# A change to a kernel

A Trainium2 kernel in raw Bass. Each change is traced through the code before it is run; then its result is given, and at the end why.

## The inputs

From the reference program:

~~~python
D_MODEL = 1024
BATCH = 1
SEQ = 512
DEPTH = 2
DEC_BATCH = 1
DEC_SEQ = 32
PAST_LEN = 1024
CHUNK = 64
KEY_BLOCK = 16
N_AB = (DEPTH + 1) // 2
N_C = DEPTH // 2
D_A = D_MODEL
P_A = 64
H_A = D_A // P_A
N_A = 128
G_A = 2
CONV_K = 4
CONV_DIM_A = D_A + 2 * G_A * N_A
H_B = 4
DK_B = D_MODEL // 2 // H_B
DV_B = D_MODEL // H_B
GLA_LOWRANK = 16
GLA_GATE_NORM = 16.0
HGRN_EXPAND = 128
H_C = D_MODEL // HGRN_EXPAND
DK_C = HGRN_EXPAND
DV_C = D_MODEL // H_C
D_C = H_C * DK_C
D_FF = 2816
EPS = 1e-6
TINY = 1e-30
IN_AB = D_A + CONV_DIM_A + H_A + 2 * H_B * DK_B + 2 * H_B * DV_B + GLA_LOWRANK
IN_C = 2 * D_C + 2 * H_C * DV_C
F32 = jnp.float32
kernel_name = 'hybrid_ssd_gla_hgrn2_macaron_stream'
~~~

The reference program's inputs, by name, type and shape:

~~~text
x_prompt: float32 [1, 512, 1024]
x_sample: float32 [1, 32, 1024]
state_ssm: float32 [1, 1, 16, 64, 128]
state_conv: float32 [1, 1, 3, 1536]
state_gla: float32 [1, 1, 4, 128, 256]
state_hgrn: float32 [1, 1, 8, 128, 128]
norm_ffn1: float32 [2, 1024]
ffn1_w_gu: float32 [2, 1024, 5632]
ffn1_w_down: float32 [2, 2816, 1024]
norm_mix: float32 [2, 1024]
ab_w_in: float32 [1, 1024, 5664]
ssm_conv_w: float32 [1, 4, 1536]
ssm_conv_b: float32 [1, 1536]
ssm_dt_bias: float32 [1, 16]
ssm_a_log: float32 [1, 16]
ssm_d: float32 [1, 16]
ssm_norm_w: float32 [1, 1024]
gla_w_gk: float32 [1, 16, 512]
gla_b_gk: float32 [1, 512]
gla_norm_w: float32 [1, 256]
ab_w_out: float32 [1, 2048, 1024]
c_w_in: float32 [1, 1024, 4096]
hgrn_lb_logits: float32 [1, 1024]
hgrn_norm_w: float32 [1, 128]
c_w_out: float32 [1, 1024, 1024]
norm_ffn2: float32 [2, 1024]
ffn2_w_gu: float32 [2, 1024, 5632]
ffn2_w_down: float32 [2, 2816, 1024]
norm_final: float32 [1024]
~~~

## The kernel

This version passes the check below. Parts that the changes do not touch are left out, as marked.

~~~python
from contextlib import ExitStack
import concourse.bass as bass
from concourse import mybir
F = mybir.dt.float32
FR = mybir.dt.float32r
I32 = mybir.dt.int32
ALU = mybir.AluOpType
ACT = mybir.ActivationFunctionType
ds = bass.ds
P = 128
D = 1024
KT = D // P
TP, TS = 512, 32
T = TP + TS
HT = T // 2
FRONT = 288
REST = T - FRONT
CH = 128
NC = TP // CH
TPAD = TP + CH
FF = 2816
FT = FF // P
GROUPS = [(0, 8), (8, 6), (14, 8)]
PLAIN = 4
PAIRS = FT - PLAIN
# ... lines 26 to 31 left out
CREDIT = 4
# ... lines 33 to 37 left out
NV = 143
# ... lines 39 to 45 left out
def dense_plan():
# ... lines 47 to 50 left out
    def ffn(tag):
        phase(f"{tag}_up", 2 * PLAIN, KT)
        for g, (_, nf) in enumerate(GROUPS):
            phase(f"{tag}_down{g}", KT, nf)
# ... lines 55 to 72 left out
def build(nc, a, o):
    phases, unit_rows = dense_plan()
    plan = {name: (u, n, k) for name, u, n, k in phases}
    with ExitStack() as ctx:
        def sem(name):
            return ctx.enter_context(nc.semaphore(name))
        def at(name, shape, offset, dt=F):
            return nc.alloc_sbuf_tensor_at(name, [P] + list(shape), dt, offset=offset)
# ... lines 81 to 91 left out
        V = at("V", [2, 4, 4 * P], w[0])
# ... lines 93 to 97 left out
        HSS = at("HSS", [D], w[0])
# ... lines 99 to 104 left out
        vec = place("vec", [NV], w)
        cst = place("cst", [36], w)
# ... lines 107 to 110 left out
        nvec = place("nvec", [48], w)
        free = w[0]
        w = [free]
# ... lines 114 to 120 left out
        w = [free]
        AB = place("AB", [2, 8, T], w, FR)
        AH, AL = AB[:, 0], AB[:, 1]
        late = w[0] + 2 * 7 * 4 * P * 4 - 9 * HT * 4
        WH, WL, WS = {}, {}, {}
        for b in (1, 0):
# ... lines 127 to 132 stand in the diff
        TG = place("TG", [2, T], w)
        AV = place("AV", [T], w)
        UR = place("UR", [HT], w)
        RT = place("RT", [T], w)
        US = place("US", [2, HT], w)
        YRS = place("YRS", [NC + 1], w)
# ... lines 139 to 145 stand in the diff
        w = [free]
        DTG = place("DTG", [T], w)
        WGK = place("WGK", [512], w)
# ... lines 149 to 152 left out
        DTK = at("DTK", [7, NC + 1, HA], yh_at)
        ROWS = at("ROWS", [T], yh_at + T * 4)
        SQY = at("SQY", [2, T], yh_at + 4 * T * 4)
        yl_at = yh_at + KT * T * 4
        Y = at("Y", [KT, T], yl_at)
        BC = place("BC", [4, T], w)
        XX = place("XX", [2, T], w)
# ... lines 160 to 165 left out
        HIO = at("HIO", [KT, P], h0_at)
# ... lines 167 to 207 left out
        ON = place("ON", [KT, T], w)
        GG = place("GG", [2, T], w)
        GOB = at("GOB", [2, KT, T], GM["xl_at"], FR)
        GOH, GOL = GOB[:, 0], GOB[:, 1]
        assert GM["qw_at"] == GM["xl_at"] + KT * T * 4
        w = [free]
# ... lines 214 to 216 left out
        PD = ctx.enter_context(nc.psum_tensor("PD", [P, 4, 512], F))
        PM = ctx.enter_context(nc.psum_tensor("PM", [P, 4, 512], F))
        cum_rows = nc.dram_tensor("cum_rows", (HA, T), F, kind="Internal").ap()
# ... lines 220 to 225 left out
        def bank(s, which):
            if s % 2 == 0:
                return {"sum": PM[:, 0, 0:HT], "front": PM[:, 2, 0:HT], "rear": PM[:, 3, 0:HT]}[which]
            b = 2 * (1 - plan[FFNS[s // PAIRS][0] + "_down0"][0] % 2)
            return {"sum": PM[:, 1, 0:HT], "front": PD[:, b, 0:HT], "rear": PD[:, b + 1, 0:HT]}[which]
        def groups(f):
            out = []
            for g, (f0, nf) in enumerate(GROUPS):
                out.append((g, nf, [PAIRS * f + t - PLAIN for t in range(f0, f0 + nf) if t >= PLAIN]))
            return out
# ... lines 236 to 242 stand in the diff
        def part_at(s, part):
            order = ("plain", "diff", "sum") if first_two(s) else ("diff", "plain", "sum")
            return 3 * s + order.index(part) + 1
        def slot_of(s):
            t = PLAIN + s % PAIRS
            return t - max(f0 for f0, _ in GROUPS if f0 <= t)
        product_at = {}
        for f in range(len(FFNS)):
            for _, _, ss in groups(f):
                turns = [(ss[0], p) for p in (1, 5, 6, 2, 7)]
                for s in ss:
# ... lines 254 to 260 stand in the diff
            return s - 1 if s % PAIRS >= 2 else s - s % PAIRS
        def two(x):
            return x.rearrange("p (s t) -> p s t", s=2)
        def tile(x, m):
            return x[:, ds(m, 1), :].rearrange("p a t -> p (a t)")
        names = """hi_ready lo_ready unit_done pair_read consts_made early_psum early_vec x_psum h_ready
# ... lines 267 to 274 left out
            pair_high pair_low pair_sums product_done pair_copied c22_made parts_high parts_made""".split()
        S = {n: sem(n) for n in names}
        raw_landed = [sem(f"raw_landed{s}") for s in range(4)]
        x_landed = [sem(f"x_landed{s}") for s in range(5)]
        pair_landed = [sem(f"pair_landed{b}") for b in range(2)]
        y_stored = sem("y_stored")
        passed = {e: sem(f"waits_passed_{e}") for e in ("sp", "pe")}
        engines = {"sp": nc.sync, "act": nc.scalar, "dve": nc.vector, "pe": nc.tensor, "pool": nc.gpsimd}
# ... lines 283 to 289 left out
        def loop(e, lo, hi, body):
# ... lines 291 to 297 left out
        def _(sp):
# ... lines 299 to 309 left out
            def first_loads():
                xp = a["x_prompt"].rearrange("b (c t) d -> t (b c) d", t=CH)
                gu = a["ffn1_w_gu"][0].rearrange("(k p) n -> p k n", p=P)
                def part(q):
                    sp.dma_start(xin[:, 0:NC, 2 * P * q:2 * P * q + 2 * P], xp[:, :, 2 * P * q:2 * P * q + 2 * P]).then_inc(x_landed[q], 16)
                def weight(b):
                    c = (b % 2) * FF + b // 2 * P
                    load(b, b, gu[:, :, c:c + P], KT).then_inc(raw_landed[b], 16)
# ... lines 318 to 334 left out
                weight(2)
                weight(3)
            def ffn(f, gu, down, start=0):
# ... lines 338 to 363 stand in the diff
            wy = a["ab_w_out"][0][0:D, :].rearrange("(k p) n -> p k n", p=P)
            wo = a["ab_w_out"][0][D:2 * D, :].rearrange("(k p) n -> p k n", p=P)
            cin = a["c_w_in"][0].rearrange("(k p) n -> p k n", p=P)
            cout = a["c_w_out"][0].rearrange("(k p) n -> p k n", p=P)
            first_loads()
            ffn(0, a["ffn1_w_gu"][0], a["ffn1_w_down"][0], 1)
# ... lines 370 to 415 left out
            for n, (dst, src) in enumerate(((o["ssm_p"], HIO), (o["ssm_s"], HSIO))):
                sp.wait_ge(S["hout_copied"], n + 1)
                for e in range(2):
                    sp.dma_start(dst.rearrange(ssm, e=2)[e * PA:(e + 1) * PA], src[e * PA:(e + 1) * PA, :, :]).then_inc(S["hout_stored"], 16)
# ... lines 420 to 439 left out
            for k, c in enumerate((0, 1, 2, NC)):
                sp.wait_ge(S["y_scaled"], k + 1)
                dst = o["y_p"][0, c * CH:(c + 1) * CH, :] if c < NC else o["y_s"][0]
                sp.dma_start(dst, yout[0:CH if c < NC else TS, c, :]).then_inc(y_stored, 16)
# ... lines 444 to 447 left out
        def _(pool):
            pool.sem_inc(S["lo_ready"], CREDIT)
# ... lines 450 to 488 left out
            pool.wait_ge(S["unit_done"], plan["ab_heads"][0] + CREDIT)
# ... lines 490 to 494 left out
        def _(act):
# ... lines 496 to 498 left out
            def hi(ps, i, k):
                hold("act", raw_landed[ps % 4], 16 * i + 16 * (ps // 4 + 1))
                if ps == plan["ab_small"][0]:
                    act.wait_ge(S["lowrank_landed"], 16)
                hold("act", S["unit_done"], 4 * i + (ps - 1 + CREDIT))
                A(whi[ps % 2][:, 0:k, :], raw[ps % 4][:, 0:k, :], ACT.Copy).then_inc(S["hi_ready"], 1)
            def run(name, evac, begun=False):
# ... lines 506 to 516 left out
                for b in range(min(4, n)):
                    ahead = u0 + 4 * i + b + 2
                    if ahead < len(unit_rows):
                        hi(ahead, 0, unit_rows[ahead])
                    evac(i, b)
            def x_high(e, m, turn, final=False):
                hold("act", S["h_ready"], turn + (e * KT + 1))
                if not final:
                    A(tile(XH, m), tile(H, m), ACT.Copy, scale=vec[:, ds(m + NORM_COL[e], 1)]).then_inc(S["xh_ready"], 1)
# ... lines 526 to 528 left out
            def x_out(e, m, turn, final=False):
                x_high(e, m, turn, final)
                x_square(e, m, turn)
            def rms(e, name=None):
# ... lines 533 to 536 left out
                if name:
                    hi(plan[name][0] + 2, 0, KT)
                act.wait_ge(S["ms_ready"], e)
                A(two(LR[:, :]), PM[:, 0:2, 0:HT], ACT.Ln, scale=1.0 / D, bias=eps[:, 0:1])
                act.drain()
                A(RS[:, :], LR[:, :], ACT.Exp, scale=-0.5).then_inc(S["rs_ready"], 1)
            def plain_hi(s):
                b = s % 2
# ... lines 545 to 551 stand in the diff
                A(WH[b][:, 3:5, :], WS[b][:, 0:2, :], ACT.Copy).then_inc(S["pair_high"], 1)
            def sum_hi(s):
                b = s % 2
                act.wait_ge(S["pair_sums"], 2 * s + 2)
                A(WH[b][:, 5:7, :], WS[b][:, 2:4, :], ACT.Copy).then_inc(S["pair_high"], 1)
            def p1_copy(s):
                act.wait_ge(S["product_done"], product_at[s, 1])
                if s >= 2:
                    act.wait_ge(S["act_made"], hidden_of(s - 2) + 1)
                A(bank(s, "sum"), bank(s, "front"), ACT.Copy).then_inc(S["pair_copied"], 1)
            def u2_copy(s):
                act.wait_ge(S["product_done"], product_at[s, 6])
                if s:
                    act.wait_ge(S["gate_scaled"], hidden_of(s - 1) + 1)
                A(US[:, 0, :], bank(s, "sum"), ACT.Copy).then_inc(S["pair_copied"], 1)
            def u3_copy(s):
                act.wait_ge(S["product_done"], product_at[s, 7])
                if s:
                    act.wait_ge(S["c22_made"], s)
                A(US[:, 1, :], bank(s, "sum"), ACT.Copy).then_inc(S["pair_copied"], 1)
# ... lines 572 to 577 left out
            def t_first(f, r):
                c = NORM_COL[FFNS[f][1]]
                act.wait_ge(S["parts_made"], 13 * f + 3 * r + 1)
                A(TF[:, 0, :], DH[:, :], ACT.Copy, scale=vec[:, c + r:c + r + 1])
                A(XN[:, :], H[:, r + 4, HT:T], ACT.Copy, scale=nvec[:, c + r + 4:c + r + 5])
                act.drain().then_inc(S["parts_high"], 1)
            def t_highs(f, r):
                act.wait_ge(S["parts_made"], 13 * f + 3 * r + 2)
                A(XT[:, 0, r, :, :], TF[:, :, :], ACT.Copy).then_inc(S["parts_high"], 1)
            def t3_highs(f):
                u0 = plan[FFNS[f][0] + "_up"][0]
                act.wait_ge(S["unit_done"], u0 + 2 * PLAIN + CREDIT)
# ... lines 590 to 596 stand in the diff
                silu_set()
                for b in range(n):
                    if 0 < b < n - 2:
# ... lines 600 to 623 stand in the diff
                        u3_copy(s)
                        if s > s0:
                            act_hi(hidden_of(s - 1), slot_of(s - 1))
                        if s < last:
                            p1_copy(s + 1)
# ... lines 629 to 639 stand in the diff
                    closing = g == len(GROUPS) - 1
                    if closing and final:
                        last_outs(f"{tag}_down{g}", e)
                        return
                    for j in range(KT):
# ... lines 645 to 655 stand in the diff
            def turned_out(m):
                act.wait_ge(S["yt_psum"], m + 1)
                A(yout[:, :, m * P:(m + 1) * P], PM[:, 2 * (m % 2):2 * (m % 2) + 2, :].rearrange("p s t -> p (s t)")[:, 0:5 * P]
                  .rearrange("p (c k) -> p c k", c=NC + 1), ACT.Copy).then_inc(S["yt_copied"], 1)
            def last_outs(name, e):
                u0, n, k = plan[name]
                logs_set()
                for m in range(n):
                    if u0 + m + 2 < len(unit_rows):
                        hi(u0 + m + 2, 0, k)
# ... lines 666 to 669 left out
                A(YRS[:, 0:NC], PD[:, 0, 0:NC], ACT.Ln, scale=1.0 / D, bias=eps[:, 0:1])
                A(YRS[0:TS, NC:NC + 1], PD[0:TS, 0, NC:NC + 1], ACT.Ln, scale=1.0 / D, bias=eps[0:TS, 0:1])
                turned_out(n - 1)
                act.drain()
                A(YRS[:, 0:NC], YRS[:, 0:NC], ACT.Exp, scale=-0.5)
                A(YRS[0:TS, NC:NC + 1], YRS[0:TS, NC:NC + 1], ACT.Exp, scale=-0.5)
                act.drain().then_inc(S["y_rs"], 1)
                act.wait_ge(S["y_rs"], 1)
                A(yout[:, 3, :], yout[:, 3, :], ACT.Copy, scale=YRS[:, 3:4]).then_inc(S["ya_scaled"], 1)
# ... lines 679 to 683 left out
            act.wait_ge(S["early_psum"], 1)
            A(vec[:, 0:16], PD[:, 2, 0:16], ACT.Copy)
            A(nvec[:, 0:16], PD[:, 2, 0:16], ACT.Copy, scale=-1.0)
            act.drain().then_inc(S["early_vec"], 1)
            def first_x(m):
                act.wait_ge(S["h_ready"], m + 1)
                A(XH[:, m, :], H[:, m, :], ACT.Copy, scale=vec[:, V_F1 + m:V_F1 + m + 1]).then_inc(S["xh_ready"], 1)
# ... lines 691 to 697 left out
            act.wait_ge(S["early_vec"], 1)
# ... lines 699 to 716 left out
            A(RCOL[:, :], SSQ[:, :], ACT.Ln, scale=1.0 / D, bias=eps[:, 0:1])
            act.drain()
            A(RCOL[:, :], RCOL[:, :], ACT.Exp, scale=-0.5).then_inc(S["early_vec"], 1)
# ... lines 720 to 731 stand in the diff
            ub, ux, uy = plan["ab_bc"][0], plan["ab_xz"][0], plan["ab_outy0"][0]
            X, E_, U, UM, EQ, LG, DTA = (DTK[:, n, :, :] for n in range(7))
            def dt_exps():
# ... lines 735 to 738 left out
                A(E_, E_, ACT.Exp, scale=-1.0)
# ... lines 740 to 744 left out
            def first_tap(k):
# ... lines 746 to 749 left out
                A(CV[k % 2][:, :], XE[k % 2][:, 0:T + 3], ACT.Identity, scale=vec[:, V_CW + CONV[k]:V_CW + CONV[k] + 1],
                  bias=vec[:, V_CB + CONV[k]:V_CB + CONV[k] + 1]).then_inc(S["first_tap"], 1)
            def conv_silu(k):
                dst = BC[:, k, :] if k < 4 else XX[:, k % 2, :]
                act.wait_ge(S["conv_ready"], k + 1)
                A(dst[:, 0:TP], CV[k % 2][:, 0:TP], ACT.Silu)
                A(dst[:, TP:T], CV[k % 2][:, TP + 3:T + 3], ACT.Silu).then_inc(S["xc_ready"], 1)
# ... lines 757 to 783 left out
            def decays(j):
                A(LM[:, :, :, :], LM[:, :, :, :], ACT.Exp, scale=-1.0).then_inc(S["lm_exp"], 1)
# ... lines 786 to 806 left out
            def y_rstd(g):
# ... lines 808 to 810 left out
                A(RY[:, :], RY[:, :], ACT.Exp, scale=-0.5).then_inc(S["y_rstd"], 1)
# ... lines 812 to 893 left out
            def heads(name, nh, m, g0, scale, t0):
# ... lines 895 to 905 left out
                def store_states(j):
                    dst = lambda which: o[state_name + which][0, 0][j:j + 1, :, :].rearrange("h k v -> k (h v)")
                    act.dma_start(dst("_p"), m["s"][:, NC - 1, :]).then_inc(S["sp_stored"], 16)
                    act.dma_start(dst("_s"), m["s"][:, NC, :]).then_inc(S["ss_stored"], 16)
# ... lines 910 to 941 left out
                def decay(j):
                    act.wait_ge(S["b_ready"], j + g0 + 1)
                    A(e1[:, :], bw[:, :], ACT.Exp, scale=scale).then_inc(S["e1_ready"], 1)
# ... lines 945 to 950 left out
                def exps(j, lo, up):
                    for n in range(lo, up):
                        act.wait_ge(S["tree_diff"], (LV - 2) * (j + g0) + (n + 1))
                        t = TP if n < 2 else T
                        A(m["xl"][:, n, 0:t], m["xl"][:, n, 0:t], ACT.Exp, scale=scale).then_inc(S["tree_exp"], 1)
# ... lines 956 to 960 left out
                def turned(j):
                    act.wait_ge(S["turned"], (nv + 1) * (j + 1) + t0)
                    for v in range(nv + 1):
                        if v < nv:
                            dst = m["vt"][:, :, v * P:(v + 1) * P]
# ... lines 966 to 997 left out
                def rstd(j):
# ... lines 999 to 1003 left out
                    A(m["rh"][:, :], m["rh"][:, :], ACT.Exp, scale=-0.5).then_inc(S["o_rstd"], 1)
# ... lines 1005 to 1167 left out
        def _(dve):
            TT, STT, TSC = dve.tensor_tensor, dve.scalar_tensor_tensor, dve.tensor_scalar
            def lo(u):
                k = unit_rows[u]
                dve.wait_ge(S["hi_ready"], u + 1)
                TT(wlo[u % 2][:, 0:k, :], raw[u % 4][:, 0:k, :],
                   whi[u % 2][:, 0:k, :].bitcast(F), ALU.subtract).then_inc(S["lo_ready"], 1)
            def lo_ahead(u0, b, i, k, last):
# ... lines 1176 to 1182 left out
                TT(wlo[u % 2][:, 0:k, :], raw[u % 4][:, 0:k, :],
                   whi[u % 2][:, 0:k, :].bitcast(F), ALU.subtract).then_inc(S["lo_ready"], 1)
# ... lines 1185 to 1193 left out
            def run_low(name, evac, count):
                u0, n, _ = plan[name]
                for m in range(n):
                    dve.wait_ge(S["unit_done"], u0 + m + 1 + CREDIT)
# ... lines 1198 to 1200 left out
            def x_low(e, m, turn):
                hold("dve", S["xh_ready"], turn + (e * KT + 1))
                STT(tile(XL, m), tile(H, m), vec[:, ds(m + NORM_COL[e], 1)], tile(XH, m).bitcast(F),
                    ALU.mult, ALU.subtract).then_inc(S["xl_ready"], 1)
            def sum_square(e, turn):
                hold("dve", S["sq_ready"], turn + (e * KT - 7))
                TT(ACC[:, :], ACC[:, :], SQ[:, :], ALU.add)
                dve.drain().then_inc(S["acc_done"], 1)
            def x_out(e, m, turn, final=False):
                if not final:
# ... lines 1211 to 1215 left out
            def with_x(e, m, turn, final=False):
                dve.sem_inc(S["h_ready"], 1)
                if final:
                    if m >= 2:
                        dve.wait_ge(S["yt_psum"], m - 1)
                    TSC(YF[:, m % 2, :], H[:, m, :], vec[:, V_FIN + m:V_FIN + m + 1], None, ALU.mult).then_inc(S["yf_ready"], 1)
                x_out(e, m, turn, final)
            def residual(scale, m, ps):
                STT(two(H[:, m, :]), pair(ps), scale, two(H[:, m, :]), ALU.mult, ALU.add)
                dve.drain().then_inc(S["pair_read"], 1)
            def scaled_residual(m, ps):
                TT(RT[:, :], line(ps), RS[:, :], ALU.mult)
                dve.drain().then_inc(S["pair_read"], 1)
                STT(H[:, m, :], RT[:, :], 0.5, H[:, m, :], ALU.mult, ALU.add)
                dve.drain()
            def diffs(s):
                b = s % 2
# ... lines 1233 to 1248 stand in the diff
                dve.drain()
                dve.wait_ge(S["pair_high"], part_at(s, "diff"))
                TT(WL[b][:, 3:5, :], WS[b][:, 0:2, :], WH[b][:, 3:5, :].bitcast(F), ALU.subtract).then_inc(S["pair_low"], 1)
# ... lines 1252 to 1258 stand in the diff
                TT(WL[b][:, 5:7, :], WS[b][:, 2:4, :], WH[b][:, 5:7, :].bitcast(F), ALU.subtract).then_inc(S["pair_low"], 1)
            def gate_front(s):
                dve.wait_ge(S["product_done"], product_at[s, 2])
                TT(TG[:, s % 2, 0:HT], bank(s, "front"), RS[:, 0:HT], ALU.mult)
            def up_rear(s):
                dve.wait_ge(S["pair_copied"], 3 * s + 3)
                TT(UR[:, :], bank(s, "rear"), US[:, 1, :], ALU.add).then_inc(S["c22_made"], 1)
            def gate_rear(s):
                dst = TG[:, s % 2, HT:T]
                dve.wait_ge(S["product_done"], product_at[s, 3])
                TT(dst, bank(s, "rear"), US[:, 0, :], ALU.add)
                dve.drain()
                TT(dst, dst, RS[:, HT:T], ALU.mult)
                dve.drain().then_inc(S["gate_scaled"], 1)
            def activation(s):
                k = hidden_of(s)
                dve.wait_ge(S["silu_done"], k + 1)
                dve.wait_ge(S["product_done"], product_at[s, 4])
                dve.wait_ge(S["ah_ready"], k)
                TT(AV[:, 0:HT], bank(s, "sum"), TG[:, s % 2, 0:HT], ALU.mult)
                TT(AV[:, HT:T], UR[:, :], TG[:, s % 2, HT:T], ALU.mult)
                dve.drain().then_inc(S["act_made"], 1)
            def act_lo(k, slot):
                dve.wait_ge(S["ah_ready"], k + 1)
                TT(AL[:, slot, :], AV[:, :], AH[:, slot, :].bitcast(F), ALU.subtract).then_inc(S["al_ready"], 1)
            def t_diff(r):
                TT(DH[:, :], H[:, r, 0:HT], H[:, r, HT:T], ALU.subtract)
                dve.drain().then_inc(S["parts_made"], 1)
            def t_rest(f, r):
                c = NORM_COL[FFNS[f][1]]
                dve.wait_ge(S["parts_high"], 9 * f + 2 * r + 1)
                STT(TF[:, 1, :], XN[:, :], -1.0, TF[:, 0, :], ALU.mult, ALU.subtract)
                STT(T3[:, r, :], H[:, r, HT:T], nvec[:, c + r:c + r + 1], XN[:, :], ALU.mult, ALU.add)
                dve.drain()
                STT(TF[:, 2, :], H[:, r + 4, 0:HT], vec[:, c + r + 4:c + r + 5], TF[:, 1, :], ALU.mult, ALU.subtract)
                dve.drain().then_inc(S["parts_made"], 1)
            def t_lows(f, r):
                dve.wait_ge(S["parts_high"], 9 * f + 2 * r + 2)
                TT(XT[:, 1, r, :, :], TF[:, :, :], XT[:, 0, r, :, :].bitcast(F), ALU.subtract)
                dve.drain().then_inc(S["parts_made"], 1)
            def t3_lows(f):
                dve.wait_ge(S["parts_high"], 9 * f + 9)
                TT(XL[:, 0:4, HT:T], T3[:, :, :], XH[:, 0:4, HT:T].bitcast(F), ALU.subtract)
                dve.drain().then_inc(S["parts_made"], 1)
            def ffn(f, e, begun=False, final=False):
                tag = FFNS[f][0]
                up0, n, _ = plan[f"{tag}_up"]
# ... lines 1306 to 1316 stand in the diff
                    if b % 2 == 0:
                        TT(TG[:, t % 2, :], line(up0 + b), RS[:, :], ALU.mult)
                        dve.drain().then_inc(S["pair_read"], 1)
# ... lines 1320 to 1323 left out
                        TT(AV[:, :], line(up0 + b), TG[:, t % 2, :], ALU.mult)
                        dve.drain().then_inc(S["pair_read"], 1)
                        dve.sem_inc(S["act_made"], 1)
# ... lines 1327 to 1343 stand in the diff
                    s0, last = ss[0], ss[-1]
# ... lines 1345 to 1352 stand in the diff
                    last_sums(s0 + 1)
                    sum_lo(s0 + 1)
                    for s in ss:
                        if s > s0:
                            activation(s - 1)
                        if s + 2 <= last:
                            diffs(s + 2)
                            sums(s + 2)
# ... lines 1361 to 1373 stand in the diff
                            sum_lo(s + 2)
                    activation(last)
                    act_lo(hidden_of(last), slot_of(last))
                    closing = g == len(GROUPS) - 1
                    if closing:
                        clear_acc()
                    for j in range(KT):
                        dve.wait_ge(S["unit_done"], u0 + j + 1 + CREDIT)
                        scaled_residual(j, u0 + j)
                        if closing:
# ... lines 1384 to 1397 stand in the diff
                dve.tensor_copy(H[:, m, :], PM[:, 2 * (m % 2):2 * (m % 2) + 2, :].rearrange("p s t -> p (s t)")[:, 0:T])
                dve.drain().then_inc(S["h_ready"], 1)
            dve.memset(xin[32:64, NC, :], 0.0)
# ... lines 1401 to 1403 left out
            dve.wait_ge(S["early_vec"], 1)
            for m in range(KT):
# ... lines 1406 to 1408 left out
                STT(XL[:, m, :], H[:, m, :], vec[:, V_F1 + m:V_F1 + m + 1], XH[:, m, :].bitcast(F),
                    ALU.mult, ALU.subtract).then_inc(S["xl_ready"], 1)
                if m == 5:
                    lo(0)
            dve.wait_ge(S["early_vec"], 2)
# ... lines 1414 to 1416 left out
            lo(1)
            lo(2)
            dve.wait_ge(S["masks_made"], 1)
            ffn(0, 1, begun=True)
            dve.wait_ge(S["early_vec"], 3)
            TT(LB[:, 0, :], vec[:, V_LB:V_LB + KT], vec[:, V_LB:V_LB + KT], ALU.subtract).then_inc(S["late_rows"], 1)
# ... lines 1423 to 1441 left out
            def row(k, ps):
                e, out = XE[k % 2], line(ps)
                dve.wait_ge(S["unit_done"], ps + 1 + CREDIT)
# ... lines 1445 to 1459 left out
            def gate_row(m):
                ps = ux + 2 * m + 1
                dve.wait_ge(S["unit_done"], ps + 1 + CREDIT)
# ... lines 1463 to 1472 left out
            def dt_plus():
                dve.wait_ge(S["dt_exp"], 1)
                TSC(U, E_, 1.0, None, ALU.add).then_inc(S["dt_plus"], 1)
# ... lines 1476 to 1581 left out
            def y_low(m):
                dve.wait_ge(S["yh_ready"], m + 1)
                TT(YL[:, m, :], Y[:, m, :], YH[:, m, :].bitcast(F), ALU.subtract).then_inc(S["yl_ready"], 1)
            def part(b):
                dve.wait_ge(S["unit_done"], uy + b + 1 + CREDIT)
# ... lines 1587 to 1665 left out
            def heads(name, nh, m, g0, weights, first, t0):
# ... lines 1667 to 1670 left out
                scale = 1.0 / 16.0
# ... lines 1672 to 1677 left out
                def units(h, b):
                    dve.wait_ge(S["unit_done"], 4 * h + (u0 + b + 1 + CREDIT))
                    if gla:
                        dst = (q_of(h), k_of(h), m["vw"][:, 0, 0:T], m["vw"][:, 1, 0:T])[b]
                        v = b - 2
                    else:
                        dst = (m["qr"][:, :], m["fr"][:, 0, :], m["vw"][:, 0, 0:T], m["gr"][:, :])[b]
# ... lines 1685 to 1691 left out
                    if gla and b == 0:
                        STT(two(dst), pair(u0 + b), float(P) ** -0.5, two(RS[:, :]), ALU.mult, ALU.mult).then_inc(S["st_ready"], 1)
                    else:
                        TT(two(dst), pair(u0 + b), two(RS[:, :]), ALU.mult).then_inc(S["st_ready"], 1)
# ... lines 1696 to 1718 left out
                def diffs(j, lo, up):
                    for n in range(lo, up):
                        hf = TREE[n]
                        t = TP if n < 2 else T
                        bn = b_[:, 0:t].rearrange("p (n s r) -> p n s r", s=2, r=hf)
                        xn = m["xl"][:, n, 0:t].rearrange("p (n s r) -> p n s r", s=2, r=hf)
                        mid = bn[:, :, 0, hf - 1:hf].broadcast_to([P, t // (2 * hf), hf])
                        TT(xn[:, :, 0, :], mid, bn[:, :, 0, :], ALU.subtract)
                        TT(xn[:, :, 1, :], bn[:, :, 1, :], mid, ALU.subtract)
                        dve.drain().then_inc(S["tree_diff"], 1)
# ... lines 1729 to 1754 left out
                def add_squares(j):
                    if gla:
                        dve.wait_ge(S["o_copied"], j + 1)
                        TT(m["sq"][:, 0, :], m["sq"][:, 0, :], m["sq"][:, 1, :], ALU.add).then_inc(S["squares_added"], 1)
# ... lines 1759 to 1782 left out
                def out(j):
                    dve.wait_ge(S["o_rstd"], j + g0 + 1)
                    for v in range(nv):
                        dst = ON[:, 2 * j + v, :] if gla else m["o"][:, v, :]
# ... lines 1787 to 1863 left out
            def gate(m):
                dve.wait_ge(S["unit_done"], plan["ab_g"][0] + m + 1 + CREDIT)
# ... lines 1866 to 1871 left out
            def gated_lo(m):
                dve.wait_ge(S["goh_ready"], m + 1)
                TT(GOL[:, m, :], ON[:, m, :], GOH[:, m, :].bitcast(F), ALU.subtract).then_inc(S["gol_ready"], 1)
# ... lines 1875 to 1918 left out
            def last_hgrn():
                u0 = plan["c_open"][0]
                def part(m):
                    dve.wait_ge(S["unit_done"], u0 + m + 1 + CREDIT)
# ... lines 1923 to 1944 left out
                def whole(m, ps):
                    dve.wait_ge(S["unit_done"], ps + 1 + CREDIT)
                    residual(1.0, m, ps)
                    dve.sem_inc(S["h_ready"], 1)
                def last_row(m):
                    if m < OPEN - 1:
                        dve.wait_ge(S["last_done"], m + 1)
                    else:
                        dve.wait_ge(S["unit_done"], plan["c_last"][0] + 1 + CREDIT)
# ... lines 1954 to 1994 left out
            for j in range(KT):
                dve.wait_ge(S["unit_done"], u0 + j + 1 + CREDIT)
# ... lines 1997 to 2016 left out
        def _(pe):
            mm = pe.matmul
            def row_products(ps, r, x, first, final, before=None):
                out = line(ps)
                front, rest = out[:, 0:FRONT], out[:, FRONT:T]
                hi, lo = whi[ps % 2][:, r, :], wlo[ps % 2][:, r, :]
# ... lines 2023 to 2052 left out
            def unit_rows(ps, r0, r1, k, x, before=None):
                if r0 == 0:
                    pe.wait_ge(S["lo_ready"], ps + 1 + CREDIT)
                    pe.wait_ge(S["pair_read"], ps - 1 + CREDIT)
# ... lines 2057 to 2080 left out
            def product(s, p):
                b, w, out = s % 2, W_OF[p], bank(s, BANK_OF[p])
                if p <= 3:
                    k0, t0 = ((0, 0), (4, 0), (4, HT))[p - 1]
                    moving = XB[:, :, k0:k0 + 4, t0:t0 + HT]
                elif p == 7:
                    moving = XB[:, :, 0:4, HT:T]
# ... lines 2088 to 2090 left out
                for q in range(4):
                    hi, lo = WH[b][:, w, q * P:(q + 1) * P], WL[b][:, w, q * P:(q + 1) * P]
                    mm(out, hi, moving[:, 0, q, :], start=q == 0 and opens, stop=False, skip_group_check=not opens)
                    mm(out, hi, moving[:, 1, q, :], start=False, stop=False, skip_group_check=not opens)
                    last = mm(out, lo, moving[:, 0, q, :], start=False, stop=q == 3, skip_group_check=not opens)
                last.then_inc(S["product_done"], 1)
            def p1(s, lines_free=0):
                if lines_free:
                    pe.wait_ge(S["pair_read"], lines_free + CREDIT)
# ... lines 2100 to 2105 stand in the diff
                product(s, 2)
            def p3(s):
                pe.wait_ge(S["pair_low"], part_at(s, "sum"))
                pe.wait_ge(S["c22_made"], s + 1)
                product(s, 3)
# ... lines 2111 to 2113 left out
            def p5(s):
                pe.wait_ge(S["pair_low"], part_at(s, "diff"))
                if s >= 2:
                    pe.wait_ge(S["gate_scaled"], hidden_of(s - 2) + 1)
                if s % PAIRS == 0:
                    pe.wait_ge(S["parts_made"], 13 * (s // PAIRS) + 12)
                product(s, 5)
            def p6(s):
                pe.wait_ge(S["pair_low"], part_at(s, "sum"))
                pe.wait_ge(S["pair_copied"], 3 * s + 1)
                product(s, 6)
            def p7(s):
                if s % PAIRS == 0:
                    pe.wait_ge(S["parts_made"], 13 * (s // PAIRS) + 13)
                pe.wait_ge(S["pair_copied"], 3 * s + 2)
                product(s, 7)
            def ffn(f, e, final=False):
                tag = FFNS[f][0]
                if f:
                    run(f"{tag}_up", XB, x_parts(e), lambda: mean_square(e), ORDER if f == 3 else None)
                else:
                    run_rest(f"{tag}_up", XB)
                    pe.wait_ge(S["rs_ready"], 1)
                    for n in range(2):
                        mm(PM[:, n, 0:HT], whi[0][:, 0, :], XH[:, 0, 0:HT], start=True, stop=True)
                for g, nf, ss in groups(f):
                    u0 = plan[f"{tag}_down{g}"][0]
                    units_before = plan[f"{tag}_up"][0] + 2 * PLAIN if g == 0 else u0
                    base = FT * f + GROUPS[g][0]
                    before = parts_of(S["ah_ready"], S["al_ready"], base, base)
                    s0, last = ss[0], ss[-1]
                    p1(s0)
                    p5(s0)
                    p6(s0)
                    p2(s0)
                    p7(s0)
                    for s in ss:
                        if s < last:
                            p1(s + 1, units_before if s == s0 else 0)
                            p4(s)
                            p2(s + 1)
                            p3(s)
                            p6(s + 1)
                            p5(s + 1)
# ... lines 2158 to 2165 stand in the diff
                        if final and g == len(GROUPS) - 1:
                            turn_out(j - 1)
            pe.sem_inc(S["unit_done"], CREDIT)
# ... lines 2169 to 2172 left out
            mm(PD[:, 2, 0:16], rows[0:16, 0, :], ident[0:16, 0:16], start=True, stop=True).then_inc(S["early_psum"], 1)
# ... lines 2174 to 2193 left out
            def low_rows(u, r0, r1):
                if r0 == 0:
                    pe.wait_ge(S["lo_ready"], u + 1 + CREDIT)
# ... lines 2197 to 2201 left out
            def rms_columns():
# ... lines 2203 to 2206 left out
                mm(PM[:, 1, 0:TS], ones[0:TS, :], DG[0:TS, NC, 0:TS], start=True, stop=True).then_inc(S["early_psum"], 1)
            def late_rows():
# ... lines 2209 to 2211 left out
                last.then_inc(S["early_psum"], 1)
# ... lines 2213 to 2385 left out
            def heads(name, nh, m, g0, t0, rows, before=None, after_first=None):
# ... lines 2387 to 2397 left out
                def turns(j):
# ... lines 2399 to 2410 left out
                    for c in range(3, NC + 1):
                        dst = PM[:, 3, (c - 2) * P:(c - 1) * P] if gla else PM[:, c - 1, HT:HT + P]
# ... lines 2413 to 2538 left out
            def last_row(q):
                ps = plan["c_last"][0]
                if q == 0:
                    pe.wait_ge(S["lo_ready"], ps + 1 + CREDIT)
# ... lines 2543 to 2585 left out
~~~

## The check

Each version is built for the chip and then run in the instruction-level simulator with its race detector on. The run must end, and the outputs must be finite and agree with the reference within bounds. A version can fail by a data race, a semaphore race, a deadlock, NaN or inf, wrong values, a read of memory that it has not written, or a refusal by the build. The simulator fills memory that was never written with NaN and refuses most reads of bytes that still belong to an earlier tile.

## Change 1, to the kernel above

~~~diff
--- before.py
+++ after.py
@@ -127,6 +127,7 @@
             WH[b] = place(f"WH{b}", [7, 4 * P], w, FR)
             WL[b] = place(f"WL{b}", [7, 4 * P], w, FR)
             WS[b] = at(f"WS{b}", [4, 4 * P], w[0] - 4 * 4 * P * 4)
+        VF = at("VF", [4, 4 * P], late + 9 * HT * 4 - 2 * 7 * 4 * P * 4)
         xt_at = w[0]
         XT = place("XT", [2, 4, 3, HT], w, FR)
         tg_at = w[0]
@@ -139,7 +140,7 @@
         DH = at("DH", [HT], late)
         XN = at("XN", [HT], late + HT * 4)
         TF = at("TF", [3, HT], late + 2 * HT * 4)
-        T3 = at("T3", [4, HT], late + 5 * HT * 4)
+        T3 = at("T3", [4, HT], free + 14 * T * 4)
         YF = at("YF", [2, T], tg_at)
         yout = at("yout", [NC + 1, D], xt_at)
         assert (NC + 1) * D <= 2 * 4 * 3 * HT
@@ -236,7 +237,9 @@
         def hidden_of(s):
             return FT * (s // PAIRS) + PLAIN + s % PAIRS
         def landing(s):
-            return s % 2 if s < PAIRS else 1 - s % 2
+            return 1 - s % 2 if s < PAIRS else s % 2
+        def blocks_of(s):
+            return VF if first_two(s) and s % 2 == 0 else V[:, landing(s)]
         def first_two(s):
             t = PLAIN + s % PAIRS
             return any(f0 <= t < f0 + 2 or (f0 == 0 and t < PLAIN + 2) for f0, _ in GROUPS)
@@ -254,7 +257,7 @@
                     if s < ss[-1]:
                         turns += [(s + 1, 1), (s, 4), (s + 1, 2), (s, 3), (s + 1, 6), (s + 1, 5), (s + 1, 7)]
                     else:
-                        turns += [(s, 4), (s, 3)]
+                        turns += [(s, 3), (s, 4)]
                 for turn in turns:
                     product_at[turn] = len(product_at) + 1
         def users(s):
@@ -338,26 +341,34 @@
                 tag = FFNS[f][0]
                 gu = gu.rearrange("(k p) n -> p k n", p=P)
                 columns(f"{tag}_up", start=start, view=lambda b, i: gu[:, :, ds(i * (2 * P) + ((b % 2) * FF + b // 2 * P), P)])
+                def pair_load(s):
+                    dst, b, t = blocks_of(s), landing(s), PLAIN + s % PAIRS
+                    dst = dst.rearrange("p a (k n) -> p (a k) n", n=P)
+                    up = gu[:, :, FF + t * P:FF + (t + 1) * P]
+                    sp.dma_start(dst[:, 0:8, :], gu[:, :, t * P:(t + 1) * P]).then_inc(pair_landed[b], 16)
+                    sp.dma_start(dst[:, 8:12, :], up[:, 4:8, :]).then_inc(pair_landed[b], 16)
+                    sp.dma_start(dst[:, 12:16, :], up[:, 0:4, :]).then_inc(pair_landed[b], 16)
+                if f:
+                    sp.wait_ge(S["parts_made"], 13 * f + 1)
+                pair_load(PAIRS * f)
                 for g, nf, ss in groups(f):
                     f0 = GROUPS[g][0]
                     u0 = plan[f"{tag}_down{g}"][0]
-                    for s in ss:
-                        b, t = landing(s), PLAIN + s % PAIRS
-                        if s in ss[:2]:
-                            sp.wait_ge(S["lo_ready"], max(u for u in range(u0) if u % 4 // 2 == b) + 1 + CREDIT)
-                        if s >= 2:
+                    for s in ss[1:]:
+                        if s in ss[1:3]:
+                            sp.wait_ge(S["lo_ready"], max(u for u in range(u0) if u % 4 // 2 == landing(s)) + 1 + CREDIT)
+                        else:
                             sp.wait_ge(S["pair_low"], 3 * (s - 1))
-                        blocks = V[:, b, :, :].rearrange("p a (k n) -> p (a k) n", n=P)
-                        sp.dma_start(blocks[:, 0:8, :], gu[:, :, t * P:(t + 1) * P]).then_inc(pair_landed[b], 16)
-                        up = gu[:, :, FF + t * P:FF + (t + 1) * P]
-                        sp.dma_start(blocks[:, 8:12, :], up[:, 4:8, :]).then_inc(pair_landed[b], 16)
-                        sp.dma_start(blocks[:, 12:16, :], up[:, 0:4, :]).then_inc(pair_landed[b], 16)
+                        pair_load(s)
                     dn = down[f0 * P:(f0 + nf) * P, :].rearrange("(k p) n -> p k n", p=P)
                     for j in range(KT):
                         u = u0 + j
                         if j < 4:
                             sp.wait_ge(S["pair_low"], 3 * (max(s for s in ss if landing(s) == u % 4 // 2) + 1))
                         load(u, u % 4, dn[:, :, j * P:(j + 1) * P], nf).then_inc(raw_landed[u % 4], 16)
+                        if j == 5 and g < len(GROUPS) - 1:
+                            sp.wait_ge(S["product_done"], product_at[ss[-1], 3])
+                            pair_load(ss[-1] + 1)
             def plain(w, col):
                 return lambda b, i: w[:, :, ds(i * (4 * P) + (col + b * P), P)]
             win = a["ab_w_in"][0].rearrange("(k p) n -> p k n", p=P)
@@ -545,7 +556,9 @@
                 act.wait_ge(pair_landed[landing(s)], 48 * (s // 2 + 1))
                 if users(s):
                     act.wait_ge(S["product_done"], product_at[users(s) - 1, 4])
-                A(WH[b][:, 0:3, :], V[:, landing(s), 0:3, :], ACT.Copy).then_inc(S["pair_high"], 1)
+                if first_two(s) and s % 2:
+                    act.wait_ge(S["pair_low"], part_at(s - 1, "sum"))
+                A(WH[b][:, 0:3, :], blocks_of(s)[:, 0:3, :], ACT.Copy).then_inc(S["pair_high"], 1)
             def diff_hi(s):
                 b = s % 2
                 act.wait_ge(S["pair_sums"], 2 * s + 1)
@@ -590,7 +603,7 @@
                 A(XH[:, 0:4, HT:T], T3[:, :, :], ACT.Copy).then_inc(S["parts_high"], 1)
             def silu_set():
                 act.preload_act_table_set("silu_and_others")
-            def ffn(f, e, name=None, final=False):
+            def ffn(f, e, name=None, final=False, after_first=None):
                 tag = FFNS[f][0]
                 up0, n, _ = plan[f"{tag}_up"]
                 s0 = PAIRS * f
@@ -600,24 +613,28 @@
                         hi(up0 + b + 2, 0, KT)
                     if b < 4:
                         t_first(f, b)
-                        t_highs(f, b)
                     if b % 2 == 0:
                         silu(FT * f + b // 2, b // 2 % 2)
                     else:
                         act_hi(FT * f + b // 2, b // 2)
-                    if b == n - 3:
+                    if b < 4:
+                        t_highs(f, b)
+                    if b == 1 and after_first:
+                        after_first()
+                    if b == 4:
                         plain_hi(s0)
                         diff_hi(s0)
-                    if b == n - 2:
+                    if b == 5:
                         sum_hi(s0)
+                    if b == 6:
+                        plain_hi(s0 + 1)
+                        diff_hi(s0 + 1)
                 for g, nf, ss in groups(f):
                     s0, last = ss[0], ss[-1]
                     u0 = plan[f"{tag}_down{g}"][0]
                     if g == 0:
                         t3_highs(f)
                     p1_copy(s0)
-                    plain_hi(s0 + 1)
-                    diff_hi(s0 + 1)
                     u2_copy(s0)
                     sum_hi(s0 + 1)
                     for s in ss:
@@ -629,11 +646,11 @@
                         if s + 2 <= last:
                             diff_hi(s + 2)
                             plain_hi(s + 2)
-                        else:
-                            hi(u0 + s + 1 - last, 0, nf)
                         silu(hidden_of(s), s % 2)
                         if s < last:
                             u2_copy(s + 1)
+                        if s + 2 > last:
+                            hi(u0 + s + 1 - last, 0, nf)
                         if s + 2 <= last:
                             sum_hi(s + 2)
                     act_hi(hidden_of(last), slot_of(last))
@@ -645,11 +662,16 @@
                         ahead = u0 + j + 2
                         if j < KT - 2 or closing:
                             hi(ahead, 0, unit_rows[ahead])
-                        if j == KT - 3 and not closing:
-                            plain_hi(last + 1)
-                            diff_hi(last + 1)
-                        if j == KT - 2 and not closing:
-                            sum_hi(last + 1)
+                        if not closing:
+                            if j == 2:
+                                plain_hi(last + 1)
+                            if j == 3:
+                                diff_hi(last + 1)
+                            if j == 4:
+                                sum_hi(last + 1)
+                            if j == 6:
+                                plain_hi(last + 2)
+                                diff_hi(last + 2)
                         if closing:
                             x_out(e, j, j)
                 rms(e, name)
@@ -720,12 +742,13 @@
             hi(2, 0, KT)
             act.wait_ge(S["early_psum"], 2)
             A(RS[:, :], PM[:, 0:2, :].rearrange("p s t -> p (s t)")[:, 0:T], ACT.Copy).then_inc(S["rs_ready"], 1)
-            act.wait_ge(S["early_psum"], 3)
-            A(vec[:, 16:NV], PM[:, 2, 16:NV], ACT.Copy)
-            A(nvec[:, 16:48], PM[:, 2, 16:48], ACT.Copy, scale=-1.0)
-            A(cst[:, :], PM[:, 2, 2 * P:2 * P + 36], ACT.Copy)
-            act.drain().then_inc(S["early_vec"], 1)
-            ffn(0, 1)
+            def late_vec():
+                act.wait_ge(S["early_psum"], 3)
+                A(vec[:, 16:NV], PM[:, 2, 16:NV], ACT.Copy)
+                A(nvec[:, 16:48], PM[:, 2, 16:48], ACT.Copy, scale=-1.0)
+                A(cst[:, :], PM[:, 2, 2 * P:2 * P + 36], ACT.Copy)
+                act.drain().then_inc(S["early_vec"], 1)
+            ffn(0, 1, after_first=late_vec)
             run("ab_small", lambda i, b: None)
             def weights(u):
                 hi(u, 0, unit_rows[u])
@@ -1233,16 +1256,16 @@
                 dve.wait_ge(pair_landed[landing(s)], 48 * (s // 2 + 1))
                 if users(s):
                     dve.wait_ge(S["product_done"], product_at[users(s) - 1, 7])
-                TT(WS[b][:, 0:2, :], V[:, landing(s), 0:3:2, :], V[:, landing(s), 3:4, :].to_broadcast([P, 2, 4 * P]), ALU.subtract)
+                TT(WS[b][:, 0:2, :], blocks_of(s)[:, 0:3:2, :], blocks_of(s)[:, 3:4, :].to_broadcast([P, 2, 4 * P]), ALU.subtract)
                 dve.drain().then_inc(S["pair_sums"], 1)
             def sums(s):
                 b = s % 2
-                TT(WS[b][:, 2, :], WS[b][:, 1, :], V[:, landing(s), 0, :], ALU.add)
+                TT(WS[b][:, 2, :], WS[b][:, 1, :], blocks_of(s)[:, 0, :], ALU.add)
             def last_sums(s):
                 b = s % 2
                 if users(s):
                     dve.wait_ge(S["product_done"], product_at[users(s) - 1, 3])
-                TT(WS[b][:, 3, :], V[:, landing(s), 1, :], WS[b][:, 2, :], ALU.subtract)
+                TT(WS[b][:, 3, :], blocks_of(s)[:, 1, :], WS[b][:, 2, :], ALU.subtract)
                 dve.drain().then_inc(S["pair_sums"], 1)
             def diff_lo(s):
                 b = s % 2
@@ -1252,7 +1275,7 @@
             def plain_lo(s):
                 b = s % 2
                 dve.wait_ge(S["pair_high"], part_at(s, "plain"))
-                TT(WL[b][:, 0:3, :], V[:, landing(s), 0:3, :], WH[b][:, 0:3, :].bitcast(F), ALU.subtract).then_inc(S["pair_low"], 1)
+                TT(WL[b][:, 0:3, :], blocks_of(s)[:, 0:3, :], WH[b][:, 0:3, :].bitcast(F), ALU.subtract).then_inc(S["pair_low"], 1)
             def sum_lo(s):
                 b = s % 2
                 dve.wait_ge(S["pair_high"], part_at(s, "sum"))
@@ -1306,11 +1329,12 @@
                 s0 = PAIRS * f
                 if not begun:
                     lo(up0 + 2)
-                t_diff(0)
                 for b in range(n):
                     k, t = FT * f + b // 2, b // 2
+                    if 0 < b < 5:
+                        t_lows(f, b - 1)
                     if b < 4:
-                        t_rest(f, b)
+                        t_diff(b)
                     if b == 0:
                         dve.wait_ge(S["rs_ready"], e)
                     dve.wait_ge(S["unit_done"], up0 + b + 1 + CREDIT)
@@ -1327,17 +1351,18 @@
                     if 0 < b < n - 2:
                         lo(up0 + b + 2)
                     if b < 4:
-                        t_lows(f, b)
-                    if b < 3:
-                        t_diff(b + 1)
-                    if b == n - 3:
+                        t_rest(f, b)
+                    if b == 4:
                         diffs(s0)
                         sums(s0)
+                    if b == 5:
                         plain_lo(s0)
-                    if b == n - 2:
                         diff_lo(s0)
+                    if b == 6:
                         last_sums(s0)
                         sum_lo(s0)
+                        diffs(s0 + 1)
+                        sums(s0 + 1)
                     if b % 2:
                         act_lo(k, t)
                 for g, nf, ss in groups(f):
@@ -1345,8 +1370,6 @@
                     u0 = plan[f"{tag}_down{g}"][0]
                     if g == 0:
                         t3_lows(f)
-                    diffs(s0 + 1)
-                    sums(s0 + 1)
                     plain_lo(s0 + 1)
                     diff_lo(s0 + 1)
                     gate_front(s0)
@@ -1361,13 +1384,13 @@
                         up_rear(s)
                         if s + 2 <= last:
                             diff_lo(s + 2)
-                        else:
-                            lo(u0 + s + 1 - last)
                         if s > s0:
                             act_lo(hidden_of(s - 1), slot_of(s - 1))
                         if s < last:
                             gate_front(s + 1)
                         gate_rear(s)
+                        if s + 2 > last:
+                            lo(u0 + s + 1 - last)
                         if s + 2 <= last:
                             last_sums(s + 2)
                             plain_lo(s + 2)
@@ -1384,14 +1407,20 @@
                             with_x(e, j, j, final)
                         if j < KT - 2 or closing and u0 + j + 2 < len(unit_rows):
                             lo(u0 + j + 2)
-                        if j == KT - 3 and not closing:
-                            diffs(last + 1)
-                            sums(last + 1)
-                            plain_lo(last + 1)
-                        if j == KT - 2 and not closing:
-                            diff_lo(last + 1)
-                            last_sums(last + 1)
-                            sum_lo(last + 1)
+                        if not closing:
+                            if j == 2:
+                                diffs(last + 1)
+                                sums(last + 1)
+                            if j == 3:
+                                plain_lo(last + 1)
+                            if j == 4:
+                                diff_lo(last + 1)
+                                last_sums(last + 1)
+                            if j == 5:
+                                sum_lo(last + 1)
+                            if j == 6:
+                                diffs(last + 2)
+                                sums(last + 2)
             dve.sem_inc(S["pair_read"], CREDIT)
             def take_x(m):
                 dve.wait_ge(S["x_psum"], m + 1)
@@ -2100,6 +2129,8 @@
                 pe.wait_ge(S["pair_low"], part_at(s, "plain"))
                 if s >= 2:
                     pe.wait_ge(S["gate_scaled"], hidden_of(s - 2) + 1)
+                else:
+                    pe.wait_ge(S["early_vec"], 3)
                 product(s, 1)
             def p2(s):
                 pe.wait_ge(S["pair_copied"], 3 * s + 1)
@@ -2158,8 +2189,8 @@
                             p7(s + 1)
                         else:
                             unit_rows(u0, 0, 2, nf, AB, before)
+                            p3(s)
                             p4(s)
-                            p3(s)
                             unit_rows(u0, 2, nf, nf, AB, before)
                     for j in range(1, KT):
                         unit(u0 + j, 0, nf, AB)
~~~

### Trace

1. Hunks, in order.
 - `VF` is a new [4, 512] fp32 view.
 - `T3` moves to `free + 14*T*4`.
 - `landing` is flipped, and `blocks_of` picks VF or V.
 - `product_at` for a group's last pair becomes (s,3),(s,4).
 - SP: `pair_load`, an early load of each group's first pair, new waits.
 - ACT `plain_hi`: wait on `pair_low`, source `blocks_of`.
 - ACT `ffn`: `t_highs` later, pair parts spread over b=4,5,6 and j=2,3,4,6, `hi` later, `after_first`.
 - `late_vec` now runs inside ffn 0.
 - DVE: sources `blocks_of`; `t_lows`, `t_diff`, `t_rest` and pair parts reordered; `lo` later.
 - PE: `p1` waits `early_vec` 3 for s<2; the last pair issues p3 before p4.

2. Addresses. `late = w0 + 28672 - 9792` with w0 just after AB, so VF starts at `late + 9792 - 28672 = w0`. The loop `for b in (1, 0)` places WH[1] first, at w0, with 7 rows of 2048 B. VF is 8192 B, so it is exactly WH[1] rows 0 to 3. T3 is 4352 B at AB rows 14 and 15, which are AL slots 6 and 7. No space grows.

3. T3 against AL. Is a slot 6 or 7 write early? The up phase of an ffn writes slots 0 to 3 only. Slot 6 is first written by `act_lo` for group 0's third pair, after `t3_lows` on DVE, and that waits `parts_high` 9f+9, which follows ACT's read of T3. It closes.

4. `parts_made` order. DVE runs diff0(1), rest0(2), then at b=1 lows0(3), diff1(4), rest1(5), ending with lows3(12) at b=4 and `t3_lows` 13. ACT waits `13f+3r+1` and `13f+3r+2`, which match. `parts_high` is first(2r+1), highs(2r+2), unchanged. DH is rewritten only after `t_lows(b-1)`, which waits past ACT's read. No cycle: at b, DVE reaches `t_rest(b)` needing `t_first(b)`, which stands before ACT's silu or `act_hi`; DVE's `act_lo` needs `act_hi`, which precedes `t_highs`.

5. `landing` counts. For s<18, landing 1 takes s=0,2,..16 and landing 0 takes s=1,..17. s=18 is the tenth on landing 0, and `48*(18//2+1)` = 480 agrees. In ffn 0, s=1 waits for lo of unit 5, s=2 for lo of unit 7, s=3 for `pair_low` 6 (pairs 0 and 1 read). V is safe.

6. Pair part counts. At b=4 to 6, DVE gives `pair_sums` 2s+1 and 2s+2, then `diffs(s0+1)` gives 2s+3. ACT does plain, diff, sum, then plain and diff of s0+1, as `part_at` says for `first_two`. In b=6 ACT's `plain_hi(s0+1)` waits `part_at(s0,"sum")`; DVE's `sum_lo(s0)` needs `sum_hi(s0)` from b=5, which needs `last_sums(s0)`, earlier in b=6. No cycle. That wait also keeps WH[1] from being written over VF before all three low parts, and thus every VF read, are done.

7. Down phase. At j=2 DVE's `diffs(last+1)` needs the VF load, which SP issues after loading u0+5. Assuming raw reuse waits for lo of u0+1 (the body of `load` is left out), that lo is issued at s=last, before j=0. At j=6 `diffs(last+2)` needs a lo up to u0+7, issued at j=5. No deadlock shows.

8. `late_vec`. PM bank 2 holds the late rows; `p1(0)` writes `bank(0,"front")`, also PM bank 2, and now waits `early_vec` 3. ffn 0's `t_first` reads the V_F1 columns, the same ones `first_x` already uses after `early_vec` 1, and `late_vec` writes columns 16 on. `late_rows` on PE was awaited before ffn 0 formerly, so it does not depend on ffn 0. It closes.

9. VF load at an ffn's start. For f≥1 it waits `13f+1`, DVE's `t_diff(0)`, after DVE has waited for the prior ffn's last products through `activation(last)` (product 4, now the final one). For f=0 any early occupants of those bytes would be in left-out lines.

10. VF load between groups. SP runs `sp.wait_ge(S["product_done"], product_at[ss[-1], 3])` then `pair_load(ss[-1] + 1)`. For g=0 of ffn 0, last is s=3, odd, so its weights are in WH[1]; pair 4 is first of its group and even, so its target is VF, WH[1] rows 0 to 3. Is every reader of those rows finished? PE's last branch is now `p3(s)` then `p4(s)`, and `product_at[3,4] = product_at[3,3] + 1`. The wait releases with p4 not yet counted.

11. Does p4 read rows 0 to 3? `W_OF` is left out. There are seven products and seven rows: plain 0..2, diff 3,4, sum 5,6. `diffs` waits for product 7 before reuse, and p5 waits "diff", so diff is p5 and p7. p3 and p6 wait "sum", and `last_sums` waits for product 3. That leaves p1, p2 and p4 for plain, and `plain_hi` waits for `product_at[..., 4]` before rewriting WH rows 0:3. So p4 reads one of rows 0 to 2 as `hi`, inside VF.

12. Does another edge order p4 before this DMA? SP's earlier waits: `pair_low` for j<4 concerns weight preparation only. The load of u0+5 reaches back to lo(u0+1), which DVE issues after `gate_rear(last)`; that waits product 3. `activation(last)`, the DVE wait on product 4, comes after that lo. ACT's `hi(u0+1)` follows `silu(last)`, needing `gate_scaled` and units up to u0-1; unit u0 finishes only after p4. None covers p4. The old turn order (s,4),(s,3) would have made product 3 cover it, since the Trainium skill's TensorE page says matmuls complete in program order; the reversed order makes the count one short.

13. The DMA write of pair last+1 and p4's twelve matmul reads of WH[1] are therefore unordered. In practice DMA latency may let p4 finish first, so values could survive; a detector of unordered accesses reports it anyway. It recurs at s=3 and s=9 and in later ffns.

14. Weighing: the semaphore counts, T3, V reuse and `late_vec` hold. The fault met first is the VF load against p4 at the end of ffn 0's group 0, unordered on every schedule. The remaining doubt is the left-out `W_OF` and `load`. The forecast is a data race in SBUF on WH[1].

Verdict before the run: it fails with a data race (chance of passing: 10 in 100).

### Result

The version failed with a data race.

~~~text
RaceCondition: Single-core race (core 0)
WRITE(VF_88) without proper synchronization with prior op READ(WH1_82) which is PE instruction #785, but this WRITE is only synchronized with PE instructions through #783. The current op is SDMA packets on HWDGE queue of SP (qSPDynamicHW) engines 0,1,2,3,4,5,6,7,8,9,10,11,12,13,14,15 (#43 on engine 0).
Prior Instruction I-11985 :  PE Matmult out=[dt.float32@PM_set+512:[[2048, 128], [1, 272]]] in=[dt.float32r@XT_89_set+3808:[[6528, 128], [1, 272]], dt.float32r@WH1_82_set+1024:[[3584, 128], [1, 128]]] start_tensor_calc=False stop_tensor_calc=False tile_size=(128, 128) tile_position=(0, 0) 
Current Instruction I-254 :  SP DMACopy out=[dt.float32@VF_88_set+1024:[[2048, 128], [128, 4], [1, 128]]] in=[dt.float32@in_ffn1_w_gu_set+2887424:[[5632, 128], [720896, 4], [1, 128]]] queue=qSPDynamicHW mode=Copy oob_is_err=True cce_op=AluOpType.bypass single_packet=False ant_dge_precooked=True  update:S[pair_landed1]+=16
~~~

## Trying a fix

Steps 10 to 13 found it. SP's up-block 4:8 DMA of pair 4 writes `VF` row 2 at +1024; PE #785, at `WH1` +1024, is a matmul of `p4(3)`. The wait covers only #783, the end of `p3(3)`. SP must wait for product 4.

~~~diff
--- before.py
+++ after.py
@@ -368,5 +368,5 @@
                         load(u, u % 4, dn[:, :, j * P:(j + 1) * P], nf).then_inc(raw_landed[u % 4], 16)
                         if j == 5 and g < len(GROUPS) - 1:
-                            sp.wait_ge(S["product_done"], product_at[ss[-1], 3])
+                            sp.wait_ge(S["product_done"], product_at[ss[-1], 4])
                             pair_load(ss[-1] + 1)
             def plain(w, col):
~~~

`product_at[ss[-1], 4]` is now the group's highest count, so all reads of `WH[1]` by its products precede the load. Units u0 to u0+5 are already requested, and `p4(last)` needs nothing that SP issues later, so no deadlock shows. No count or space changes. The remaining risk is a hidden fault: the `VF` load of a later ffn waits only for `13 * f + 1`, and the earlier users of those bytes stand partly in left-out lines. Chance of passing: 80 in 100.

The patched version passed the check.

The patched wait orders the load between groups after the group's last product, and the check passed. Nothing was run on a chip. The patch cures the fault by adding the missing order; the loads of `VF` can no longer overlap p4. The forecast's claim that `p4(last)` needs nothing issued later rests partly on p4's left-out waits. The printed code shows no second wait with this slip.

## Why change 1 failed

The deciding rule is that some wait before the load must cover the last product that reads the bytes. It comes from the code: `product_at` numbers p4 after p3, and the Trainium skill's TensorE page has matmuls complete in program order.

Its DMA page has any semaphore wait made by the issuing sequencer before dispatch, not by the DMA engines. SP's waits did not reach p4, so a chip could overwrite p4's weights while p4 still reads them. Before the change, pairs were loaded only into `V`, not over `WH[1]`.

The trace in hindsight. Steps 10 to 12 decided it and hold: the load over `WH[1]`, the wait one product short, and no other edge covering p4.

Step 13 is false in "p4's twelve matmul reads of WH[1]": `product` issues twelve matmuls, but a third take `lo` from `WL[b]`, so eight read `WH[1]`. Its remark on DMA latency is a guess, not run.

Step 11 inferred p4's row because `W_OF` is left out; the message settles row 2. Steps 7 and 12 assumed the body of `load`; for step 12 the message settles it, since the DMA was ordered only through #783. Step 9 left any early occupants of VF's bytes open; the patched version passes with that load unchanged, which settles it for the simulator only.

To carry over. When a change loads new data by DMA over a buffer, or changes the order of the products that read it, check that some wait before the load covers the last product, in issue order, that reads those rows. A later count serves as well.
